# A change to a kernel

A Trainium2 kernel in raw Bass. Each change is traced through the code before it is run; then its result is given, and at the end why.

## The inputs

From the reference program:

~~~python
D_MODEL = 2048
BATCH = 1
SEQ = 256
DEPTH = 1
N_MIXERS = 3
EXPAND = 2
D_INNER = EXPAND * D_MODEL
CHUNK = 128
A_GROUPS = 8
A_GROUP_DIM = D_INNER // A_GROUPS
B_GROUPS = 8
B_GROUP_DIM = D_INNER // B_GROUPS
POOL_WINDOWS = (2, 4, 8, 16)
C_GROUPS = len(POOL_WINDOWS)
C_GROUP_DIM = D_INNER // C_GROUPS
EPS = 1e-6
FOX_HEADS = 8
FOX_HD = 128
FOX_WIDTH = FOX_HEADS * FOX_HD
Q_BLOCK = 128
MLSTM_HEADS = 4
MLSTM_DQK = 128
MLSTM_DV = 256
MLSTM_QK_WIDTH = MLSTM_HEADS * MLSTM_DQK
MLSTM_V_WIDTH = MLSTM_HEADS * MLSTM_DV
MLSTM_CHUNK = 64
D_FF = 5632
CONV_W = 3
OFF_FQ = 0
OFF_FK = OFF_FQ + FOX_WIDTH
OFF_FV = OFF_FK + FOX_WIDTH
OFF_FF = OFF_FV + FOX_WIDTH
OFF_MQ = OFF_FF + FOX_HEADS
OFF_MK = OFF_MQ + MLSTM_QK_WIDTH
OFF_MV = OFF_MK + MLSTM_QK_WIDTH
OFF_MO = OFF_MV + MLSTM_V_WIDTH
OFF_MI = OFF_MO + MLSTM_V_WIDTH
OFF_MF = OFF_MI + MLSTM_HEADS
OFF_GA = OFF_MF + MLSTM_HEADS
OFF_GM = OFF_GA + D_MODEL
D_IN = OFF_GM + D_MODEL
_drawn_inputs = setup_inputs
def setup_inputs(seed=0):
    out = dict(first_inputs(seed))
    for name, value in second_inputs(seed + 1).items():
        if name != "x":
            out[name + "_2"] = value
    return out
def setup_inputs(seed=0):
    import zlib
    import numpy as np
    out = dict(_drawn_inputs(seed))
    spreads = {}
    factors = {'a_v_gain': 4.802,
     'q_norm_g_2': 3.874,
     'k_norm_g_2': 3.06,
     'm_i_bias_2': 64.0,
     'conv_b_2': 4.084}
    for name, (base, spread) in spreads.items():
        noise = np.random.default_rng([zlib.crc32(name.encode()), seed]).standard_normal(out[name].shape)
        drawn = base * np.exp(spread * noise) if base else spread * noise
        out[name] = __import__('jax').numpy.asarray(drawn.astype(out[name].dtype))
    for name, factor in factors.items():
        out[name] = (out[name] * factor).astype(out[name].dtype)
    return out
~~~

## The kernel

This version passes the check below. Parts that the changes do not touch are left out, as marked.

~~~python
import concourse.bass as bass
from concourse import mybir
import numpy as np
from collections import namedtuple
P = 128
S = 256
D = 2048
E = 4096
FF = 5632
KD, KE, KF = D // P, E // P, FF // P
GROUPS = 8
HEADS = 8
M_HEADS = 4
EPS = 1e-6
COLS = 512
ROWS_PER_CHUNK = 2
CHUNK = ROWS_PER_CHUNK * COLS
CHUNK_ROWS = ROWS_PER_CHUNK * P
RING = 4
# ... lines 20 to 24 left out
FQ, FK, FV, FG, MQ, MK, MV, MO, MI, MF, GA, GM, END = (
# ... lines 26 to 47 left out
PARAMS = {}
_n = 0
for _name, _w in (("a_norm", KD), ("norm1", KD), ("norm2", KD), ("b_s", GROUPS),
                  ("conv0", 2 * KF), ("conv1", 2 * KF), ("conv2", 2 * KF), ("conv_b", 2 * KF),
                  ("q_norm", 1), ("k_norm", 1), ("m_norm", 2 * M_HEADS), ("gate_bias", 16)):
# ... lines 53 to 62 stand in the diff
AM_SPLITS = (80, 82, 84, 86)
WIDE_STEPS = {
    "v": (((0, None), (1, None), (2, None), (3, None)),
# ... lines 66 to 79 left out
UG_FIRST = ((0, "C0"), (0, "C1"), 1, (0, "C2"), 5, (0, "C3"), (1, "C0"), 7, 6, (1, "C1"), (1, "C2"), (1, "C3"),
            3, 2, 4, (3, "C0"), (3, "C1"), (3, "C2"), (3, "C3"))
UG_ORDER = ((0, "C0"), (0, "C1"), (0, "C2"), (0, "C3"), (1, "C0"), 1, 5, (1, "C1"), (1, "C2"), (1, "C3"), 7, 6,
            (3, "C0"), (3, "C1"), 3, 2, 4, (3, "C2"), (3, "C3"))
UG_ITEMS = len(UG_ORDER)
# ... lines 85 to 105 stand in the diff
                _c += 1
SPREAD = ("ug", "vv", "side")
WIDE = tuple(WIDE_STEPS) + SPREAD
PLAIN = ("C0", "C1", "C2", "C3")
MIXED = (1, "C0", 5, 7, "C1", 6, 3, "C2", 4, 2, "C3")
MIXED_LATE = ("C0", 1, "C1", 5, 7, "C2", 6, 3, "C3", 4, 2)
Item = namedtuple("Item", "phase group product turn half row")
ITEMS, FIRST_ITEM = [], {}
for _name, _counts in PHASES:
    FIRST_ITEM[_name] = len(ITEMS)
    if _name == "ug":
        for _g in range(GROUPS):
            for _step in UG_ORDER if _g else UG_FIRST:
                if isinstance(_step, int):
                    ITEMS.append(Item("ug", _g, _step, UG_TURN, None, None))
                else:
                    _turn, _k = _step[0], int(_step[1][1])
                    ITEMS.append(Item("ug", _g, 0, _turn, _k // 2, 2 * _turn + _k % 2))
        continue
    if _name in MID_ORDER:
        for _g, _order in enumerate(MID_ORDER[_name]):
            for _step in _order:
                if isinstance(_step, int):
                    ITEMS.append(Item(_name, _g, _step, MID_TURN, None, None))
                else:
                    _turn, _k = _step[0], int(_step[1][1])
# ... lines 132 to 136 left out
    for _g, _steps in enumerate(WIDE_STEPS[_name]):
        for _turn, _by_products in _steps:
            for _what in (PLAIN if _by_products is None else MIXED_LATE if _name in ("gm1", "out2") else MIXED):
                if _what in PLAIN:
                    _k = int(_what[1])
# ... lines 142 to 147 left out
    return not item.product or item.phase in SPREAD and item.product in (3, 2)
CHUNK_ITEMS = [n for n, item in enumerate(ITEMS) if in_ring(item)]
CHUNK_COUNT = {n: c for c, n in enumerate(CHUNK_ITEMS)}
QUADS = [(item.phase, item.group, item.turn) for item in ITEMS if item.product == 1]
GROUPS_BY_PRODUCTS = list(dict.fromkeys(quad[:2] for quad in QUADS))
B11, B12, B22, B21 = range(4)
PRODUCT_OF = {1: B11, 5: B11, 7: B12, 6: B11, 3: B22, 4: B11, 2: B21}
NEXT_IN_PLACE = {7: B11, 3: B12, 4: B22, 2: B21}
UG_NEXT_IN_PLACE = {7: B12, 4: B11}
# ... lines 157 to 159 left out
ONE_BANK = {1: 1, 5: 1, 7: 1, 6: 1}
RESULT_OF = {2: 0, 4: 1, 3: 2}
GAIN_AT = {FIRST_ITEM["ug"] + (-24, -8, 29, 48, 67, 86, 105, 124)[i]: i for i in range(GROUPS)}
# ... lines 163 to 169 stand in the diff
             FIRST_ITEM["out1"] + 5: ("out1", B11), FIRST_ITEM["out1"] + 6: ("out1", B12),
             FIRST_ITEM["out1"] + 8: ("out1", B22), FIRST_ITEM["out1"] + 10: ("out1", B21),
             FIRST_ITEM["down"] + 10: ("down", B11), FIRST_ITEM["down"] + 11: ("down", B12),
             FIRST_ITEM["down"] + 13: ("down", B22), FIRST_ITEM["down"] + 14: ("down", B21),
             FIRST_ITEM["gm0"] - 4: ("gm0", B11), FIRST_ITEM["gm0"] - 3: ("gm0", B12),
# ... lines 175 to 188 left out
def quad_of(item):
    return QUADS.index((item.phase, item.group, item.turn))
# ... lines 191 to 195 left out
    return (UG_NEXT_IN_PLACE if item.phase in SPREAD else NEXT_IN_PLACE).get(item.product)
def block_row(q, b):
    phase, g, turn = QUADS[q]
    return chunk_in_stream(phase, g, 1 if b in (B12, B22) else 0, 2 * turn + (1 if b in (B22, B21) else 0))
def loads_of_block(q, b):
    return sum(phase not in SPREAD or b in (B11, B12) for phase, _, _ in QUADS[:q + 1])
def spread_quads(q):
    return sum(phase in SPREAD for phase, _, _ in QUADS[:q + 1])
def mid_quads(phase, g):
    return sum(name in MID_ORDER and (FIRST_ITEM[name], group) < (FIRST_ITEM[phase], g) for name, group, _ in QUADS)
def item_at_slot(phase, c):
    return FIRST_ITEM[phase] + SLOTS[phase].index(c)
def own_banks(phase, g):
    if phase in ("ug", "vv"):
        return UG_OWN_BANK
    if phase == "side":
# ... lines 212 to 219 stand in the diff
    return SUM_TURNS[{"gm1": "gm0", "ug": "v", "side": "vv"}.get(phase, phase)].index(turn)
def sums_ahead(phase):
    return sum(len(turns) for name, turns in SUM_TURNS.items() if FIRST_ITEM[name] < FIRST_ITEM[phase])
def own_ahead(phase, g=0):
    return sum((FIRST_ITEM[name], group) < (FIRST_ITEM[phase], g) for name, group in GROUPS_BY_PRODUCTS)
# ... lines 225 to 229 left out
    return max(n for n, item in enumerate(ITEMS) if (item.phase, item.group) == (phase, g) and
               banks_of(item) & {2 * half, 2 * half + 1})
# ... lines 232 to 241 left out
    if phase in WIDE:
# ... lines 243 to 252 left out
        self.engine, self.sem, self.done = engine, sem, 0
# ... lines 254 to 257 left out
def build(nc, x, x_tokens, stream, w_s, params, gain_rows, final_rows, gate_w, identity, consts, out):
# ... lines 259 to 266 left out
    def sb(name, region, offset, shape, dt=F32):
        return nc.alloc_sbuf_tensor_at(name, shape, dt, offset=at[region] + int(offset))
    raw = sb("raw", "ring", 0, [P, RING, CHUNK])
# ... lines 270 to 338 left out
    ga = sb("ga", "y", 48 * kib, [P, 4, 2, COLS])
    GA_PLACE = (2, 3, 0, 1)
    mid_sums = Sums(sb, "mid", [("y", 48 * kib)], [("y", 52 * kib)], ("y", 0), ("y", 4 * kib))
# ... lines 342 to 349 stand in the diff
    z_sq = sb("z_sq", "y", 84 * kib, [P, 2, COLS])
    hm_sq = sb("hm_sq", "y", 80 * kib, [P, 2, S])
    hm_pair = [sb(f"hm{k}", "y", (84 + 2 * k) * kib, [P, 2, S]) for k in range(2)]
# ... lines 353 to 355 left out
    tiny = 93 * kib
    gz = sb("gz", "y", tiny, [P, 2, 16])
    gn = sb("gn", "y", tiny + 128, [P, 2, 16])
    gl = sb("gl", "y", tiny + 256, [P, 2, 16])
    gr = sb("gr", "y", tiny + 736, [P, 2, 32])
    head_pick = sb("head_pick", "y", tiny + 992, [64, 16])
    ones_r = sb("ones_r", "y", tiny + 1088, [64, P], F32R)
    fold = sb("fold", "y", tiny + 1696, [32, 16])
    b_cum = sb("b_cum", "y", tiny + 512, [P, 2, M_HEADS])
    col = sb("col", "y", tiny + 544, [P, 16])
    q_ss = sb("q_ss", "y", tiny + 608, [P, 8])
    q_ms = sb("q_ms", "y", tiny + 640, [P, 8])
    q_rstd = sb("q_rstd", "y", tiny + 672, [P, 8])
    q_factor = sb("q_factor", "y", tiny + 704, [P, 8])
    hm_ss = sb("hm_ss", "y", tiny + 1600, [P, 2])
    m_ms = sb("m_ms", "y", tiny + 1632, [P, 2])
    m_rstd = sb("m_rstd", "y", tiny + 1664, [P, 2])
    gw_raw = sb("gw_raw", "mix", 0, [P, KD * 16])
    gw_both = sb("gw_both", "mix", kib, [P, KD, 2, 16], F32R)
# ... lines 375 to 405 left out
    def wide(phase, g):
        if phase in MID_ORDER:
            return mid_wide[phase, g]
        return gated[g] if phase == "ug" else by_phase[phase]
# ... lines 410 to 423 left out
    scale = sb("scale", "small", tail + 224, [P, 2])
    scale_half = sb("scale_half", "small", tail + 256, [P, 2])
# ... lines 426 to 428 left out
    def param(name, k=0, n=1):
        a, _ = PARAMS[name]
# ... lines 431 to 434 left out
    X, SV = XS[:, 0:2, :], XS[:, 2:4, :]
# ... lines 436 to 446 left out
    sem = Sems()
    raw_full = [sem[f"raw_full{i}"] for i in range(RING)]
    block_full = [sem[f"block_full{b}"] for b in range(4)]
    hi_ready, lo_ready, mm_done = sem["hi_ready"], sem["lo_ready"], sem["mm_done"]
# ... lines 451 to 461 left out
    with block:
        @block.sync
        def _(sp):
            sp.dma_start(raw[:, 0, half_chunk(0)], stream[0][:, half_chunk(0)]).then_inc(sem["first_half_in"], 16)
            sp.dma_start(raw[:, 0, half_chunk(1)], stream[0][:, half_chunk(1)]).then_inc(raw_full[0], 16)
            load_x(sp, 1)
            for c in (1, 2, 3):
                sp.dma_start(raw[:, c, :], stream[stream_of(ITEMS[c])]).then_inc(raw_full[c], 16)
                load_x(sp, 1 + c)
            sp.dma_start(par[:, KD:N_PARAMS], params[:, KD:N_PARAMS]).then_inc(sem["params_in"], 16)
            def load_block(q, b):
                phase, g, _ = QUADS[q]
                sp.dma_start(wide(phase, g).blocks[buffer_of(q, b)][:], stream[block_row(q, b)]).then_inc(block_full[b], 16)
            for n, item in enumerate(ITEMS):
                if next_in_place(item) is not None and quad_of(item) + 1 < len(QUADS):
                    q = quad_of(item)
                    if QUADS[q + 1][0] == item.phase:
                        sp.wait_ge(lo_ready, n + 1)
                        load_block(q + 1, next_in_place(item))
# ... lines 481 to 494 stand in the diff
                        sp.wait_ge(sem["am_lo_ready"], 4)
                    if phase == "out2" and b in (B22, B21):
                        sp.wait_ge(group_read[1], group_of("pa1", 1)[2])
                    if phase == "out1" and b in (B11, B12):
                        sp.wait_ge(sem["sv_ready"], GROUPS)
                    if phase == "out1" and b == B22:
                        sp.wait_ge(sem["sv_read"], GROUPS)
                    if phase == "out1" and b == B21:
                        sp.wait_ge(sem["y_ready"], GROUPS)
                    load_block(QUADS.index((phase, of[0], MID_TURN)) if of else quads_ahead(phase), b)
                if n in GAIN_AT:
                    i = GAIN_AT[n]
                    if i == 0:
                        sp.wait_ge(sem["in_lo_ready"], 6)
                    if i >= 2:
                        sp.wait_ge(sem["sv_read"], i - 1)
                    sp.dma_start(gain_row[:, i % 2, :], gain_rows[i]).then_inc(sem[f"gain_in{i % 2}"], 16)
            sp.wait_ge(sem["out_ready"], 1)
            sp.dma_start(out[:, 0, col_block(3)], xw[:, 0, col_block(3)]).then_inc(sem["stored"], 16)
            sp.wait_ge(sem["out_ready"], 3)
            sp.dma_start(out[:, 1, last_half(1)], xw[:, 1, last_half(1)]).then_inc(sem["stored"], 16)
            sp.wait_ge(sem["stored"], 16 * 6)
        @block.tensor
        def _(pe):
# ... lines 519 to 534 left out
            def features(a_both, quads=None, before=0):
                def chunk(buf, slot, k, last):
                    if quads and k % 2 == 0:
                        pe.wait_ge(sem[quads], before + k // 2 + 1)
                    blocks = [(b, j) for b in range(4) for j in range(ROWS_PER_CHUNK)]
# ... lines 540 to 556 left out
            def one(phase, g, k, chunk):
                buf, end, read = group_of(phase, g)
# ... lines 559 to 575 left out
            def opens(item, bank):
                key = (item.phase, item.group, bank)
                new = key not in opened
                if new:
                    opened.add(key)
                    _, _, read = group_of(item.phase, 2 * item.group + bank // 2)
# ... lines 582 to 784 left out
                    pe.wait_ge(sem["m_scaled"], n - 3)
# ... lines 786 to 790 left out
                blocks_turned(wide("side", n // 2).half[n % 2]).then_inc(sem["qk_turned"], 1)
            def scores(n):
# ... lines 793 to 802 left out
                for a, w, t in TILES:
                    to = X[:, n // HEADS, a:a + w]
# ... lines 805 to 816 left out
            def values(n):
# ... lines 818 to 823 left out
                    pe.wait_ge(sem["m_values_read"], n - HEADS)
# ... lines 825 to 833 left out
                ins.then_inc(sem["head_ready"], 1)
            def m_turned(m):
                pe.wait_ge(sem["hm_scaled"], m + 1)
                pe.wait_ge(sem["probs_t_ready"], min(ALL_HEADS, HEADS + m + 2))
# ... lines 838 to 843 left out
            for n in range(items_of("side")):
                c = SLOTS["side"][n]
                at_item = FIRST_ITEM["side"] + n
                item = ITEMS[at_item]
                pe.wait_ge(lo_ready, at_item + 1)
                step = wide_product if item.product else wide_chunk
# ... lines 850 to 862 stand in the diff
                n, step = divmod(c - HEAD_AT, 4)
                if step == 0 and 0 <= n < ALL_HEADS:
                    scores(n)
                if step == 3 and 0 <= n < ALL_HEADS:
                    transposes(n)
                if step == 0 and 0 <= n - 1 < ALL_HEADS:
# ... lines 869 to 878 left out
            for p in range(2):
                gm, pa, pm = f"gm{p}", f"pa{p}", f"pm{p}"
                for n in range(items_of(gm)):
                    at_item = FIRST_ITEM[gm] + n
                    item = ITEMS[at_item]
                    pe.wait_ge(lo_ready, at_item + 1)
# ... lines 885 to 940 left out
            for n in range(items_of("down")):
                at_item = FIRST_ITEM["down"] + n
                item = ITEMS[at_item]
                pe.wait_ge(lo_ready, at_item + 1)
# ... lines 945 to 956 left out
        def _(act):
            activation = nc.scalar.activation
            steps = Steps(act, sem["act_step"])
            def high_of_chunk(n):
                item = ITEMS[n]
                if not in_ring(item):
                    b, q = PRODUCT_OF[item.product], quad_of(item)
# ... lines 964 to 970 stand in the diff
                else:
                    c = CHUNK_COUNT[n]
                    of = raw[:, c % RING, :]
                    act.wait_ge(raw_full[c % RING], 16 * (c // RING + 1))
                if n >= RING:
                    act.wait_ge(mm_done, n - RING + 1)
                activation(w_hi[:, n % RING, :], of[:], ACT.Copy).then_inc(hi_ready, 1)
# ... lines 978 to 981 left out
            def done(phase, g):
                buf, end, read = group_of(phase, g)
                act.wait_ge(mm_done, end)
                return G[buf], group_read[buf], read
            def by_token(to, product, func, by):
                for t in range(2):
                    ins = activation(to[:, t, :], product[:, t, :], func, scale=by[:, t:t + 1])
                return ins
# ... lines 990 to 1059 left out
            def v_taken(q):
                product, read, _ = done("v", q)
# ... lines 1062 to 1120 left out
            def u_gelu(i):
                _, end, read = group_of("ug", 2 * i)
                act.wait_ge(group_read[0], read)
                by_token(gated[i].act, gated[i].act, ACT.Gelu_apprx_tanh, scale).then_inc(sem["u_act_ready"], 1)
            def gate_t(i):
                _, end, read = group_of("ug", 2 * i + 1)
# ... lines 1127 to 1163 left out
            for n in range(items_of("out1")):
                split("out1", n)
                if n == 0:
                    act.wait_ge(lo_ready, FIRST_ITEM["out1"])
# ... lines 1168 to 1180 left out
            def mid_copies(at_item):
                item = ITEMS[at_item]
                phase, g, p = item.phase, item.group, item.product
                if p not in (1, 5, 7):
# ... lines 1185 to 1192 stand in the diff
            def half_result(phase, n):
                buf, _, read = group_of(phase, n)
                act.wait_ge(group_read[buf], read)
                return wide(phase, n // 2).half[n % 2]
            def vv_out(n):
                if n == 0:
                    act.wait_ge(sem["scale_ready"], 2)
                by_token(vv[:, :, col_block(n)], half_result("vv", n), ACT.Copy, scale).then_inc(sem["vv_out"], 1)
            def gate_a_tanh(n):
                by_token(ga[:, GA_PLACE[n - 8]], half_result("side", n), ACT.Tanh, scale_half).then_inc(sem["ga_ready"], 1)
            for n in range(items_of("vv")):
# ... lines 1204 to 1206 left out
                if c == 0:
                    act.wait_ge(lo_ready, FIRST_ITEM["vv"])
# ... lines 1209 to 1214 left out
                if c in (1, 2, 4, 5):
                    squares(2 + c // 3, (c - 1) % 3)
                if c in (14, 16, 30):
# ... lines 1218 to 1223 stand in the diff
                    continue
                sums_high("gm0", c - 96)
                if c == 0:
                    vv_out(3)
# ... lines 1228 to 1242 stand in the diff
                    n = QK_T_AT.index(c)
                    act.wait_ge(sem["qk_turned"], n + 1)
                    gain = (q_gain[:, 0:1], param("k_norm"))[n % 2] if n < 4 else 1.0
                    activation(qk[:, QK_TILE[n]:QK_TILE[n] + 4, :], TR, ACT.Copy, scale=gain).then_inc(sem["qk_ready"], 1)
                if c in (55, 63):
# ... lines 1248 to 1263 stand in the diff
                    if n:
                        act.wait_ge(sem["probs_t_psum"], n)
                    for a, w, t in TILES:
# ... lines 1267 to 1271 left out
                if step == 3 and 0 <= n < ALL_HEADS:
                    act.wait_ge(sem["probs_t_psum"], n + 1)
                    if n:
                        act.wait_ge(sem["head_ready"], n)
                    activation(probs_t[:], PT[:, 0:384], ACT.Copy).then_inc(sem["probs_t_ready"], 1)
                if step == 0 and 0 <= n - 1 < ALL_HEADS:
                    n -= 1
                    act.wait_ge(sem["head_ready"], n + 1)
                    if n < HEADS:
                        activation(am[:, n, :], OUT[:, 0:S], ACT.Copy).then_inc(sem["fox_read"], 1)
# ... lines 1282 to 1287 left out
                if c in AM_SPLITS:
                    q = AM_SPLITS.index(c)
                    act.wait_ge(sem["m_done"], M_HEADS)
                    activation(am_hi[:, 4 * q:4 * q + 4, :], am[:, 4 * q:4 * q + 4, :],
                               ACT.Copy).then_inc(sem["am_hi_ready"], 1)
            def merged_high(i):
                act.wait_ge(sem["merged_turned"], i + 1)
                activation(g_hi[:, 4 * i:4 * i + 4, :], TR, ACT.Copy, scale=0.5).then_inc(sem["merged_hi_ready"], 1)
            for p in range(2):
# ... lines 1297 to 1304 stand in the diff
                for n in range(8):
                    split(pa, n)
                    if n in (1, 3):
                        h = n // 2
                        act.wait_ge(group_read[h], group_of(gm, h)[2])
                        by_token(gate_m[h], gate_m[h], ACT.Tanh, scale_half).then_inc(sem["gate_m_ready"], 1)
# ... lines 1311 to 1326 left out
            def take_low(i, g):
                buf, end, _ = group_of("up", 2 * i + g)
# ... lines 1329 to 1380 left out
        def _(dve):
# ... lines 1382 to 1384 left out
            def low_of_chunk(n):
                item = ITEMS[n]
                if not in_ring(item):
                    of = wide(item.phase, item.group).blocks[buffer_of(quad_of(item), PRODUCT_OF[item.product])][:]
                else:
                    of = raw[:, CHUNK_COUNT[n] % RING, :]
                dve.wait_ge(hi_ready, n + 1)
                v.tensor_tensor(w_lo[:, n % RING, :], of, w_hi[:, n % RING, :].bitcast(F32),
                                ALU.subtract).then_inc(lo_ready, 1)
            def block_sum(item, to, a, b):
                to, a, b = (wide(item.phase, item.group).blocks[buffer_of(quad_of(item), k)] for k in (to, a, b))
                v.tensor_tensor(to[:], a[:], b[:], ALU.add).then_inc(sem["block_sums"], 1)
            def block_sums(n):
                item, before = ITEMS[n], ITEMS[n - 1]
                if item.product == 1:
                    q = quad_of(item)
                    dve.wait_ge(block_full[B11], 16 * loads_of_block(q, B11))
# ... lines 1402 to 1407 stand in the diff
                    q = quad_of(before)
                    dve.wait_ge(block_full[B22], 16 * loads_of_block(q, B22))
                    dve.wait_ge(sem["block_sums"], sums_made(q, 5))
                    block_sum(before, B12, B22, B12)
                elif item.product == 5:
                    dve.wait_ge(lo_ready, n + 1)
                    block_sum(item, B11, B22, B11)
                elif item.product == 6:
                    dve.wait_ge(block_full[B21], 16 * loads_of_block(quad_of(item), B21))
                    dve.wait_ge(lo_ready, n + 1)
# ... lines 1418 to 1423 left out
            def done(phase, g):
                buf, end, read = group_of(phase, g)
                dve.wait_ge(mm_done, end)
                return G[buf], group_read[buf], read
            def low(to, of, hi, count, value, after):
                dve.wait_ge(sem[count], value)
                return v.tensor_tensor(to, of, hi.bitcast(F32), ALU.subtract).then_inc(sem[after], 1)
# ... lines 1431 to 1478 left out
            def own_products(phase, n):
                p1, u_a, u_b = by_phase[phase].p1, by_phase[phase].u_a, by_phase[phase].u_b
                for name, g in GROUPS_BY_PRODUCTS:
                    if name != phase:
                        continue
                    after = n - product_item(phase, g, last_by_products(phase, g), 6)
# ... lines 1485 to 1498 left out
            def v_result(q):
                half = q % 2
# ... lines 1501 to 1614 left out
            def added(phase, q, of):
                product, read, value = done(phase, q)
# ... lines 1617 to 1626 left out
            def add_products(phase, n, to):
                p1, u_a, u_b = by_phase[phase].p1, by_phase[phase].u_a, by_phase[phase].u_b
                for g in range(2):
                    n0, n1 = col_block(2 * g), col_block(2 * g + 1)
                    at_6 = product_item(phase, g, last_by_products(phase, g), 6)
                    after = n - at_6
# ... lines 1633 to 1672 left out
            def mid_own_products(phase, n):
                for name, g in GROUPS_BY_PRODUCTS:
                    if name != phase:
                        continue
                    of, at_6 = wide(phase, g), product_item(phase, g, MID_TURN, 6)
                    after = n - at_6
                    if after == 0:
                        dve.wait_ge(sem["p1_ready"], own_ahead(phase, g) + 1)
                        dve.wait_ge(mm_done, at_6 + 1)
                        link(v.tensor_tensor(of.u_a, of.p1, XS[:, own_banks(phase, g)[6], :], ALU.subtract))
                    if after == 1:
                        dve.wait_ge(sem["own_copied"], 2 * mid_quads(phase, g) + 2)
# ... lines 1685 to 1691 stand in the diff
                    for h in range(2):
                        if name == phase and n == half_end(phase, g, h):
                            buf, end, _ = group_of(phase, 2 * g + h)
                            half = wide(phase, g).half[h]
                            dve.wait_ge(mm_done, end)
                            dve.wait_ge(sem["own_read"], own_ahead(phase, g) + 1)
                            v.tensor_tensor(half[:], G[h], half[:], ALU.subtract if h else ALU.add).then_inc(group_read[h], 1)
            for n in range(items_of("vv")):
# ... lines 1700 to 1714 left out
                if c == 9:
                    dve.wait_ge(sem["rstd_ready"], 3)
                    v.tensor_tensor(scale[:], n_rstd[:, 0:2], n_rstd[:, 2:4], ALU.mult).then_inc(sem["scale_ready"], 1)
                    dve.wait_ge(sem["scale_ready"], 2)
                    v.tensor_scalar(scale_half[:], scale[:], 0.5, None, ALU.mult).then_inc(sem["scales_ready"], 1)
# ... lines 1720 to 1723 left out
            def row(n):
                to, rows = head_row[n % 2], rows_split[:].bitcast(F32)
                v.tensor_scalar(to[:, 0:P], rows[:, 0:P], head_pick[:, n:n + 1], None, ALU.mult)
                v.tensor_scalar(to[:, P:P + S], rows, head_pick[:, n:n + 1], None, ALU.mult).then_inc(sem["head_row_ready"], 1)
            for n in range(items_of("side")):
# ... lines 1729 to 1732 left out
                if c is None:
                    continue
                if c == 0:
# ... lines 1736 to 1752 stand in the diff
                    v.tensor_copy(b_cum[:], cum[:, :, 8:12])
                    v.tensor_copy(gr[:, :, 12:16], gz[:, :, 12:16])
                    v.tensor_tensor(gr[:, :, 8:12], gz[:, :, 12:16], cum[:, :, 8:12],
                                    ALU.subtract).then_inc(sem["gr_ready"], 1)
# ... lines 1757 to 1771 stand in the diff
                    link(v.tensor_reduce(q_ss[:], z_sq[:].rearrange("p t (h d) -> p (t h) d", d=P), AXIS.X, ALU.add))
                    for t in range(2):
                        at_q = slice(4 * t, 4 * t + 4)
                        ins = v.tensor_scalar(q_ms[:, at_q], q_ss[:, at_q], scale_sq[:, t:t + 1], 1.0 / P, ALU.mult, ALU.mult)
                    link(ins)
                    v.tensor_scalar(q_ms[:], q_ms[:], EPS, None, ALU.add).then_inc(sem["q_ms_ready"], 1)
                if c - 2 in Q_SQUARES_AT:
                    n = Q_SQUARES_AT.index(c - 2)
                    dve.wait_ge(sem["q_rstd_ready"], n + 1)
                    if n:
                        dve.wait_ge(sem["q_scaled"], n)
                    for t in range(2):
                        at_q = slice(4 * t, 4 * t + 4)
                        ins = v.tensor_scalar(q_factor[:, at_q], q_rstd[:, at_q], scale[:, t:t + 1], None, ALU.mult)
                    link(ins)
                    by_head = wide("side", n // 2).half[n % 2][:].rearrange("p t (h d) -> p (t h) d", d=P)
                    v.tensor_tensor(by_head, by_head, q_factor[:].unsqueeze(2).broadcast_to([P, 8, P]),
                                    ALU.mult).then_inc(sem["q_scaled"], 1)
                n, step = divmod(c - HEAD_AT, 4)
                if step == 0 and 0 <= n < ALL_HEADS:
# ... lines 1792 to 1795 left out
                    for a, w, t in TILES:
                        ins = v.tensor_tensor_reduce(logits[:, a:a + w], X[:, 0, a:a + w], mask[:, S - w:S],
                                                     scale=1.0, scalar=-3e38, op0=ALU.add, op1=ALU.max,
# ... lines 1799 to 1810 left out
                if step == 1 and 0 <= n < ALL_HEADS:
# ... lines 1812 to 1814 left out
                    else:
                        for a, w, t in TILES:
                            ins = v.tensor_tensor_reduce(probs[:, a:a + w], X[:, 1, a:a + w], probs[:, a:a + w],
                                                         scale=float(P) ** -0.5, scalar=0.0, op0=ALU.mult,
# ... lines 1819 to 1828 left out
                if step == 0 and 0 <= m < M_HEADS:
                    dve.wait_ge(sem["hm_sq_ready"], m + 1)
                    buf, _, read = group_of("side", 6 + m // 2)
# ... lines 1832 to 1836 left out
                        sem["m_values_read"], 1)
# ... lines 1838 to 1842 left out
                    dve.wait_ge(sem["m_values_read"], m + 1)
# ... lines 1844 to 1870 left out
            def a_projected(p, h):
                product, read_a, read = done(f"pa{p}", h)
# ... lines 1873 to 1875 left out
            def m_projected(p, h):
                dve.wait_ge(sem["gate_m_ready"], 2 * p + h + 1)
                product, read_m, read = done(f"pm{p}", h)
# ... lines 1879 to 1927 left out
            def scaled(i, g):
                buf, end, read = group_of("up", 2 * i + g)
# ... lines 1930 to 1935 left out
            def conv_taps(i, g, to):
# ... lines 1937 to 1944 left out
                after = sem[("cg_ready", "cv_ready")[g]]
# ... lines 1946 to 2011 left out
        def _(pool):
            p = nc.gpsimd
            def rstd(to, of, count, value, after):
                pool.wait_ge(sem[count], value)
# ... lines 2016 to 2022 stand in the diff
                if item.product == 1:
                    pool.wait_ge(sem["block_sums"], sums_made(q, 5))
                else:
                    pool.wait_ge(lo_ready, n + 1)
                p.dma_start(wide(item.phase, item.group).blocks[to][:], stream[block_row(q, b)], accum_op=ALU.add).then_inc(
                    sem[f"block_added{product}"], 16)
            pool.wait_ge(sem["minus_half_ready"], 1)
            for n in range(1, FIRST_ITEM["end"]):
                add_block(n)
                if n == FIRST_ITEM["v"] + 18:
                    rstd(n_rstd[:, 0:2], n_ms[:, 0:2], "ms_ready", 1, "rstd_ready")
                if n == FIRST_ITEM["ug"] + 6:
                    rstd(v_stat[:, 4:6], v_stat[:, 2:4], "v_ms_ready", 1, "v_rstd_ready")
                if n == FIRST_ITEM["vv"] + 13:
# ... lines 2037 to 2043 stand in the diff
                        rstd(m_rstd[:], m_ms[:], "m_ms_ready", m + 1, "m_rstd_ready")
                if n == FIRST_ITEM["up"]:
                    rstd(n_rstd[:, 0:2], n_ms[:, 0:2], "ms_ready", 4, "rstd_ready")
# ... lines 2047 to 2050 left out
def lay_out(i):
# ... lines 2052 to 2055 left out
    ga, gm = chunks_of(w2[:, GA:GM]), chunks_of(w2[:, GM:END])
# ... lines 2057 to 2110 left out
~~~

## The check

Each version is built for the chip and then run in the instruction-level simulator with its race detector on. The run must end, and the outputs must be finite and agree with the reference within bounds. A version can fail by a data race, a semaphore race, a deadlock, NaN or inf, wrong values, a read of memory that it has not written, or a refusal by the build. The simulator fills memory that was never written with NaN and refuses most reads of bytes that still belong to an earlier tile.

## Change 1, to the kernel above

~~~diff
--- before.py
+++ after.py
@@ -53,10 +53,10 @@
     PARAMS[_name] = (_n, _n + _w)
     _n += _w
 N_PARAMS = _n
-HEAD_AT = 22
+HEAD_AT = 24
 ALL_HEADS = HEADS + M_HEADS
-QK_T_AT = (17, 19, 33, 35, 47, 49)
-Q_SQUARES_AT = (14, 16, 30, 32)
+QK_T_AT = (19, 21, 35, 37, 51, 53)
+Q_SQUARES_AT = (15, 16, 31, 32)
 QK_TILE = (0, 8, 4, 12, 16, 20)
 WARM_UP = 17
 X_PARTS = ((0, 2), (2, 4), (4, 8), (8, 12), (12, 16))
@@ -85,21 +85,20 @@
 UG_HALF_ENDS = (16, 18)
 MID_TURN = 0
 MID_PAIRED = ((1, "C0"), (1, "C1"), (1, "C2"), (1, "C3"), (2, "C0"), 1, 5, (2, "C1"), (2, "C2"), (2, "C3"), 7, 6,
-              (3, "C0"), (3, "C1"), 3, 2, 4, (3, "C2"), (3, "C3"))
-MID_SINGLE = ((1, "C0"), (1, "C1"), (1, "C2"), (1, "C3"), (2, "C0"), 1, (2, "C1"), 5, (2, "C2"), (2, "C3"), 7,
-              (3, "C0"), 6, (3, "C1"), 3, 2, 4, (3, "C2"), (3, "C3"))
+              (3, "C0"), (3, "C1"), 2, 3, 4, (3, "C2"), (3, "C3"))
+MID_SINGLE = ((1, "C0"), (1, "C1"), (2, "C0"), (2, "C1"), (3, "C0"), (3, "C1"), (1, "C2"), 1, (1, "C3"), 5,
+              (2, "C2"), (2, "C3"), 7, (3, "C2"), 6, 2, 3, 4, (3, "C3"))
 MID_PLAIN = tuple((_t, f"C{2 * _h + _k}") for _h in range(2) for _t in range(4) for _k in range(2))
 MID_ORDER = {"vv": (MID_PAIRED,) * 2,
-             "side": (MID_PAIRED, MID_SINGLE, MID_SINGLE, MID_PLAIN, MID_SINGLE, MID_SINGLE)}
-MID_HALF_ENDS = (16, 18)
-NO_SLOT = (5, 10, 14)
+             "side": (MID_PAIRED, MID_SINGLE, MID_SINGLE, MID_PLAIN, MID_SINGLE, MID_PLAIN)}
+NO_SLOT = {MID_PAIRED: (5, 10, 14), MID_SINGLE: (9, 15, 17), MID_PLAIN: ()}
 SLOTS = {}
 for _name, _orders in MID_ORDER.items():
     SLOTS[_name] = []
     for _g, _order in enumerate(_orders):
         _c = 16 * _g
         for _k in range(len(_order)):
-            if len(_order) > 16 and _k in NO_SLOT:
+            if _k in NO_SLOT[_order]:
                 SLOTS[_name].append(None)
             else:
                 SLOTS[_name].append(_c)
@@ -163,7 +162,6 @@
 BLOCKS_AT = {FIRST_ITEM["vv"] - 5: ("vv", B11), FIRST_ITEM["vv"] - 4: ("vv", B12),
              FIRST_ITEM["side"] - 3: ("side", B12), FIRST_ITEM["side"] - 2: ("side", B11),
              FIRST_ITEM["side"] + 66: ("side", B11, 4), FIRST_ITEM["side"] + 67: ("side", B12, 4),
-             FIRST_ITEM["side"] + 88: ("side", B11, 5), FIRST_ITEM["side"] + 89: ("side", B12, 5),
              FIRST_ITEM["ug"] - 6: ("ug", B11), FIRST_ITEM["ug"] - 5: ("ug", B12),
              FIRST_ITEM["v"] + 8: ("v", B11), FIRST_ITEM["v"] + 9: ("v", B12),
              FIRST_ITEM["v"] + 10: ("v", B22), FIRST_ITEM["v"] + 12: ("v", B21),
@@ -212,8 +210,8 @@
         return ONE_BANK if g else TWO_BANKS
     return OWN_BANK
 def sums_made(q, p):
-    ahead = sum(1 if phase in SPREAD else 4 for phase, _, _ in QUADS[:q])
-    return ahead + {5: 1, 7: 2, 6: 3, 4: 4}[p]
+    ahead = sum(1 if phase == "ug" else 2 if phase in MID_ORDER else 4 for phase, _, _ in QUADS[:q])
+    return ahead + ({5: 1, 4: 2} if QUADS[q][0] in MID_ORDER else {5: 1, 7: 2, 6: 3, 4: 4})[p]
 def buffer_of(q, b):
     return b if b == B21 or QUADS[q][0] in SPREAD else (b + q - quads_ahead(QUADS[q][0])) % 3
 def sum_slot(phase, turn):
@@ -342,8 +340,7 @@
     mid_wide = {}
     for name, phase, groups, blocks, halves in (
             ("mv", "vv", (0, 1), (8, 12), (40, 44)), ("mq", "side", (0,), (8, 12), (40, 44)),
-            ("mk", "side", (1, 2), (56, 60), (40, 44)), ("ma", "side", (4,), (8, 12), (56, 60)),
-            ("mb", "side", (5,), (32, 36), (40, 44))):
+            ("mk", "side", (1, 2), (56, 60), (40, 44)), ("ma", "side", (4,), (8, 12), (56, 60))):
         made = Mid(sb, name, blocks, halves, mid_sums)
         mid_wide.update({(phase, g): made for g in groups})
     am = sb("am", "y", 64 * kib, [P, KD, S])
@@ -481,14 +478,14 @@
                 if in_ring(item) and CHUNK_COUNT[n] + RING < len(CHUNK_ITEMS):
                     c = CHUNK_COUNT[n] + RING
                     sp.wait_ge(lo_ready, n + 1)
+                    if item.phase in MID_ORDER and item.product == 2:
+                        sp.wait_ge(sem["block_sums"], sums_made(quad_of(item), 4))
                     sp.dma_start(raw[:, c % RING, :], stream[stream_of(ITEMS[CHUNK_ITEMS[c]])]).then_inc(
                         raw_full[c % RING], 16)
                 if n in BLOCKS_AT:
                     phase, b, *of = BLOCKS_AT[n]
                     if phase == "side" and of == [4]:
                         sp.wait_ge(sem["scores_read"], HEADS)
-                    if phase == "side" and of == [5]:
-                        sp.wait_ge(sem["head_ready"], ALL_HEADS)
                     if phase == "down":
                         sp.wait_ge(sem["f_lo_ready"], UP_TURNS)
                     if phase == "gm0":
@@ -850,13 +847,13 @@
                 step(item, norm_mid.hi, norm_mid.lo, at_item % RING).then_inc(mm_done, 1)
                 if c is None:
                     continue
-                if c == 1:
+                if c == 2:
                     gate_logits()
-                if c == 2:
+                if c == 3:
                     gates_by_token()
-                if c == 6:
+                if c == 8:
                     running_sums()
-                if c == 8:
+                if c == 10:
                     gate_rows()
                 if c in QK_T_AT:
                     qk_turned(QK_T_AT.index(c))
@@ -964,7 +961,7 @@
                     of = wide(item.phase, item.group).blocks[buffer_of(q, b)]
                     if item.product in (1, 3, 2):
                         act.wait_ge(block_full[b], 16 * loads_of_block(q, b))
-                    elif item.phase in SPREAD and item.product != 5:
+                    elif item.phase in SPREAD and item.product != 5 and not (item.phase in MID_ORDER and item.product == 4):
                         act.wait_ge(sem[f"block_added{item.product}"], 16 * spread_quads(q))
                     else:
                         act.wait_ge(sem["block_sums"], sums_made(q, item.product))
@@ -1185,8 +1182,6 @@
                     return
                 if p in (1, 5) and (phase, g) in (("vv", 1), ("side", 0)):
                     act.wait_ge(sem["vv_out"], (1 if p == 1 else 2) + (2 if phase == "side" else 0))
-                if p == 1 and (phase, g) == ("side", 5):
-                    act.wait_ge(sem["m_values_read"], M_HEADS)
                 act.wait_ge(mm_done, at_item + 1)
                 to = {1: wide(phase, g).p1, 5: wide(phase, g).p5, 7: wide(phase, g).p7}[p]
                 activation(to, XS[:, own_banks(phase, g)[p], :], ACT.Copy).then_inc(sem["p1_ready" if p == 1 else "own_copied"], 1)
@@ -1218,6 +1213,14 @@
                     vv_out((14, 16, 30).index(c))
             for n in range(items_of("side")):
                 c = SLOTS["side"][n]
+                if c in Q_SQUARES_AT:
+                    k = Q_SQUARES_AT.index(c)
+                    if k:
+                        act.wait_ge(sem["q_ms_ready"], k)
+                    activation(z_sq[:], half_result("side", k)[:], ACT.Square).then_inc(sem["z_sq_ready"], 1)
+                if c in (47, 48):
+                    half = half_result("side", c - 43)
+                    by_token(half, half, ACT.Copy, scale).then_inc(sem["m_scaled"], 1)
                 split("side", n)
                 mid_copies(FIRST_ITEM["side"] + n)
                 if c is None:
@@ -1228,15 +1231,15 @@
                 if c == 0:
                     act.wait_ge(sem["gw_in"], 16)
                     activation(gw_both[:, :, 0, :], gw_raw[:].rearrange("p (a b) -> p a b", b=16), ACT.Copy).then_inc(sem["gw_hi_ready"], 1)
-                if c == 1:
+                if c == 2:
                     act.wait_ge(sem["gate_z_ready"], 1)
                     activation(gate_z[:].rearrange("p a b -> p (a b)"), OUT[0:32, :], ACT.Copy).then_inc(sem["gate_z_read"], 1)
                     activation(ones_r[:], ones[0:64, :], ACT.Copy).then_inc(sem["ones_r_ready"], 1)
-                if c == 3:
+                if c == 4:
                     act.wait_ge(sem["gn_ready"], 1)
                     steps.link(activation(gl[:], gn[:], ACT.Exp))
                     activation(gl[:], gl[:], ACT.Ln, bias=1.0).then_inc(sem["ln_ready"], 1)
-                if c == 8:
+                if c == 10:
                     act.wait_ge(sem["rows_t_ready"], 1)
                     activation(rows_split[0:32, :], OUT[0:32, 0:S], ACT.Copy).then_inc(sem["rows_hi_ready"], 1)
                 if c in QK_T_AT:
@@ -1248,16 +1251,12 @@
                     n = c // 8
                     product, read, _ = done("side", n)
                     by_token(mo[:, :, col_block(n - 6)], product, ACT.Tanh, scale_half).then_inc(read, 1)
-                if c in (46, 48):
-                    half = half_result("side", c // 2 - 19)
-                    by_token(half, half, ACT.Copy, scale).then_inc(sem["m_scaled"], 1)
-                if c in (78, 80, 94):
-                    gate_a_tanh({78: 8, 80: 9, 94: 10}[c])
-                if c in Q_SQUARES_AT:
-                    n = Q_SQUARES_AT.index(c)
-                    if n:
-                        act.wait_ge(sem["q_ms_ready"], n)
-                    activation(z_sq[:], half_result("side", n)[:], ACT.Square).then_inc(sem["z_sq_ready"], 1)
+                if c in (87, 95):
+                    n = c // 8
+                    product, read, _ = done("side", n)
+                    by_token(ga[:, GA_PLACE[n - 8]], product, ACT.Tanh, scale_half).then_inc(read, 1)
+                if c in (79, 80):
+                    gate_a_tanh(c - 71)
                 n, step = divmod(c - HEAD_AT, 4)
                 if step == 1 and 0 <= n < ALL_HEADS:
                     act.wait_ge(sem["max_ready"], n + 1)
@@ -1297,8 +1296,6 @@
                 gm, pa, pm = f"gm{p}", f"pa{p}", f"pm{p}"
                 for n in range(items_of(gm)):
                     split(gm, n)
-                    if p == 0 and n == 0:
-                        gate_a_tanh(11)
                     if p and n == 1:
                         merged_high(1)
                     first_product(gm, FIRST_ITEM[gm] + n)
@@ -1402,6 +1399,10 @@
                     dve.wait_ge(block_full[B12], 16 * loads_of_block(q, B12))
                     dve.wait_ge(lo_ready, n + 1)
                     block_sum(item, B11, B12, B11)
+                elif item.phase in MID_ORDER and item.product == 2:
+                    dve.wait_ge(lo_ready, n + 1)
+                    to = wide(item.phase, item.group).blocks[B11]
+                    v.tensor_tensor(to[:], to[:], raw[:, CHUNK_COUNT[n] % RING, :], ALU.add).then_inc(sem["block_sums"], 1)
                 elif item.phase in SPREAD:
                     return
                 elif before.product == 1:
@@ -1685,7 +1686,6 @@
                         link(v.tensor_tensor(of.p7, of.p7, of.u_a, ALU.add))
                     if after == 2:
                         link(v.tensor_tensor(of.u_a, of.p5, of.u_a, ALU.add))
-                    if after == 3:
                         v.tensor_tensor(of.p5, of.p5, of.p7, ALU.add).then_inc(sem["own_read"], 1)
             def mid_results(phase, n):
                 for name, g in GROUPS_BY_PRODUCTS:
@@ -1736,17 +1736,17 @@
                     v.tensor_tensor(fold[:], ident[0:32, 0:16], ident[0:32, 16:32], ALU.add).then_inc(sem["fold_ready"], 1)
                     low(gw_both[:, :, 1, :], gw_raw[:].rearrange("p (a b) -> p a b", b=16), gw_both[:, :, 0, :],
                         "gw_hi_ready", 1, "gw_ready")
-                if c == 2:
+                if c == 3:
                     dve.wait_ge(sem["gz_ready"], 1)
                     for t in range(2):
                         ins = v.scalar_tensor_tensor(gz[:, t, :], PT[:, t * 16:(t + 1) * 16], scale[:, t:t + 1],
                                                      param("gate_bias", 0, 16), ALU.mult, ALU.add)
                     link(ins)
                     v.scalar_tensor_tensor(gn[:], gz[:], -1.0, gz[:], ALU.mult, ALU.min).then_inc(sem["gn_ready"], 1)
-                if c == 5:
+                if c == 6:
                     dve.wait_ge(sem["ln_ready"], 1)
                     v.scalar_tensor_tensor(gl[:], gz[:], 0.0, gl[:], ALU.min, ALU.subtract).then_inc(sem["gl_ready"], 1)
-                if c == 7:
+                if c == 9:
                     dve.wait_ge(sem["cum_ready"], 1)
                     cum = OUT[:, 0:32].rearrange("p (t c) -> p t c", t=2)
                     v.tensor_scalar(gr[:, :, 0:8], cum[:, :, 0:8], -1.0, None, ALU.mult)
@@ -1757,15 +1757,15 @@
                 if c == 3:
                     v.memset(gr[:, :, 16:32], 0.0)
                     v.tensor_tensor(head_pick[:], ident[0:64, 0:16], ident[0:64, 32:48], ALU.add)
-                if c == 8:
+                if c == 10:
                     low(rows_split[32:64, :], OUT[0:32, 0:S], rows_split[0:32, :], "rows_hi_ready", 1, "rows_ready")
-                if c == 10:
+                if c == 12:
                     dve.wait_ge(sem["rows_ready"], 1)
                     dve.wait_ge(sem["late_in"], 16)
                     row(0)
                     row(1)
-                if c - 1 in Q_SQUARES_AT:
-                    n = Q_SQUARES_AT.index(c - 1)
+                if c in Q_SQUARES_AT:
+                    n = Q_SQUARES_AT.index(c)
                     dve.wait_ge(sem["z_sq_ready"], n + 1)
                     if n:
                         dve.wait_ge(sem["q_rstd_ready"], n)
@@ -2016,7 +2016,7 @@
                 p.tensor_tensor(to, of, minus_half[:, 0:of.shape[1]], ALU.pow).then_inc(sem[after], 1)
             def add_block(n):
                 item = ITEMS[n]
-                if item.phase not in SPREAD or item.product not in (1, 5, 6):
+                if item.phase not in SPREAD or item.product not in ((1, 5, 6) if item.phase == "ug" else (1, 5)):
                     return
                 q = quad_of(item)
                 product, to, b = {1: (7, B12, B22), 5: (6, B11, B22), 6: (4, B11, B21)}[item.product]
@@ -2037,7 +2037,7 @@
                     rstd(n_rstd[:, 0:2], n_ms[:, 0:2], "ms_ready", 2, "rstd_ready")
                     rstd(n_rstd[:, 2:4], n_ms[:, 2:4], "ms_ready", 3, "rstd_ready")
                 for k in range(4):
-                    if n == item_at_slot("side", Q_SQUARES_AT[k] + 1) + RING:
+                    if n == item_at_slot("side", Q_SQUARES_AT[k]) + RING:
                         rstd(q_rstd[:], q_ms[:], "q_ms_ready", k + 1, "q_rstd_ready")
                 for m in range(M_HEADS):
                     if n == item_at_slot("side", HEAD_AT + 4 * (HEADS + 1 + m)) + RING:
~~~

### Trace

1. Hunks in order.
   - Head and transpose slots move: `HEAD_AT` 24, `QK_T_AT`, `Q_SQUARES_AT`.
   - Mid orders: product 2 goes before 3, `MID_SINGLE` is rearranged, side group 5 becomes `MID_PLAIN`, and `NO_SLOT` is keyed by order.
   - `BLOCKS_AT` drops the group 5 loads.
   - `sums_made` counts two sums per mid quad.
   - `mb` is removed from `mid_wide`.
   - SP waits for `block_sums` before reloading a product 2 ring slot, and loses the `head_ready` wait.
   - PE gate steps move later.
   - ACT product 4 waits on `block_sums`. One `m_values_read` wait is dropped. Squares and `m_scaled` move ahead of `split`, and gates 10 and 11 are read straight from PSUM.
   - DVE adds the raw B21 chunk to B11. `own_read` comes one item earlier, and the gate slots shift.
   - Pool makes no product 6 accumulate for mid phases, and its rstd slots shift.

2. Orders. `MID_SINGLE` holds turn 1 C0..C3, turn 2 C0..C3, turn 3 C0..C3 and seven products: 19 entries. `NO_SLOT` (9, 15, 17) leaves 16 slots, and (5, 10, 14) does the same for paired. Plain has 16 entries and none removed. Slots 0..95 of `side` are therefore all present, and every `item_at_slot` lookup succeeds. Group starts are 0, 19, 38, 57, 73 and 92.

3. Does the sum count agree? A mid quad increments `block_sums` at product 1 and at product 2. `sums_made` gives 2 per mid quad ahead and offsets 5:1, 4:2. Mid products 7 and 6 still use `block_added7` and `block_added6`, so the missing keys 7 and 6 are never looked up for mid. A `ug` quad makes one sum and counts one. Six mid quads give 12 ahead of later phases, which matches.

4. Is `block_added4` now short? ACT waits `16 * spread_quads(q)`, which would count mid quads if they preceded `ug`. The Pool's `ms_ready` values run 1 in `v`, 2 and 3 in `vv`, 4 in `up`, and its `ug` step sits between `v` and `vv`. `sum_slot` also pairs `ug` with `v`. So `ug` comes first, its counts cover only `ug`, and mid product 4 no longer waits there. Closed.

5. The new DVE add reads `raw[:, CHUNK_COUNT[n] % RING, :]` and writes B11 at product 2. The raw bytes have landed, since `lo_ready` n+1 follows `hi_ready`, which follows `raw_full`. B11 was last read for product 6, an earlier item, and ACT's read is covered by `hi_ready`. The accumulate by DMA into B11 is waited for through `block_added6`. The reader, ACT at product 4, waits `sums_made(q, 4)`. The slot reload waits the same count. The next B11 load waits `lo_ready` of product 4. Both operands are SBUF tensors of one chunk shape, legal on DVE. DVE makes the sum right after product 2's low part, before it needs the high part of 3 or 4, so no cycle forms.

6. Own products. In single order product 6 stands at 14, so `after == 2` falls at 16. `half_end` for half 0 is at product 4, index 17, and half 1 ends at 18. `own_read` is therefore raised first. The two additions at `after == 2` are separated by `link`, as the chained ones before them are.

7. Squares. At c = 15 (item 18) ACT needs `group_read` for half 0, which DVE raises at item 16. At c = 16 (item 19) it needs `q_ms_ready` 1, which DVE makes at c = 15 after `z_sq_ready` 1. Pool serves rstd at items 22 and 23, before group 1's first product at 26. DVE scales at c = 17 and 18, and PE turns at 19 and 21. Group 1: c = 31 and 32 (items 37 and 38), Pool at 41 and 42, group 2's product 1 at 45, turns at 35 and 37. Group 2: `m_scaled` at 47 and 48, turns at 51 and 53. No engine waits on its own later work.

8. Are halves at 40 and 44 KiB overwritten early by the next group? ACT passes `qk_turned` 4 at c = 37 before it copies group 2's product 5 (index 9, after slot 40). The group 0 to group 1 hand-over is likewise closed at c = 21.

9. Heads. Head 4 comes at 40 after turns at 35 and 37, and head 8 at 56 after 51 and 53: the same distances as before. Head 11 scores at 68 and DVE reads `X[:, 1]` at 69. Group 4's product 1, also in XS, is at 71. Before, that product sat between slots 68 and 69 with its read at 67, so the distance does not shrink. The PE wait for that bank stands in lines left out. The last m rstd is tied to slot 72, ahead of `AM_SPLITS` at 80. The removed `m_values_read` wait guarded a group 5 copy that no longer exists.

10. Gates. The chain is PE 2, ACT 2, PE 3, DVE 3, ACT 4, DVE 6, PE 8, DVE 9, PE 10, ACT and DVE 10, DVE 12. Each step follows its producer.

11. Direct gates. At c = 87 and 95, `n` is 10 and 11, ending the plain halves as 55 and 63 do. ACT reads PSUM and writes `ga` places 0 and 1, at 48..56 KiB, where the mid sums lay. ACT passed `group_read` for halves 8 and 9 at 79 and 80, after DVE's group 4 work, so that overwrite is ordered. The semaphore raised is `read`, replacing the DVE release that the by-products path made.

12. `ga_ready` now reaches 2 instead of 4. Does a consumer wait for more? `a_projected` continues in lines left out, so the printed lines do not show such a wait. The order itself holds without it: `pa` matmuls need ACT's later high parts and the G banks released after these reads, and `a_projected` begins with `done`. A hidden wait for 3 or 4 would hang.

13. Weighing. The riskiest new access is the raw-to-B11 add; it is closed by `sp.wait_ge(sem["block_sums"], sums_made(quad_of(item), 4))` and ACT's matching wait. The open risk is the lower `ga_ready` total, which only unseen lines could turn into a hang. The printed lines support a forecast that the version passes.

Verdict before the run: it passes the check (chance of passing: 60 in 100).

### Result

The version failed with a data race.

~~~text
RaceCondition: Single-core race (core 0)
WRITE(q_rstd_143) without proper synchronization with prior op READ(q_rstd_143) which is DVE instruction #714, but this WRITE is only synchronized with DVE instructions through #712.
Prior Instruction I-17873 : DVE TensorScalarPtr wait:S[q_rstd_ready]>=1 out=[dt.float32@q_factor_144_set:[[8, 128], [1, 4]]] in=[dt.float32@q_rstd_143_set:[[8, 128], [1, 4]], dt.float32@scale_240_set:[[2, 128], [1, 1]]] op0=AluOpType.mult reverse0=False op1=AluOpType.bypass reverse1=False apply_transpose=False is_tensor_scalar_addr=False is_scalar_tensor_tensor=False is_tensor_tensor_scan=False negate_second_output=False 
Current Instruction I-20092 :  PL TensorTensor wait:S[q_ms_ready]>=2 out=[dt.float32@q_rstd_143_set:[[8, 128], [1, 8]]] in=[dt.float32@q_ms_142_set:[[8, 128], [1, 8]], dt.float32@minus_half_233_set:[[8, 128], [1, 8]]] op=AluOpType.pow  update:S[q_rstd_ready]++1
~~~

## Why change 1 failed

Another version passed the same check. Against the failing version:

~~~diff
--- before.py
+++ after.py
@@ -362,7 +362,7 @@
     col = sb("col", "y", tiny + 544, [P, 16])
     q_ss = sb("q_ss", "y", tiny + 608, [P, 8])
     q_ms = sb("q_ms", "y", tiny + 640, [P, 8])
-    q_rstd = sb("q_rstd", "y", tiny + 672, [P, 8])
+    q_rstd = sb("q_rstd", "y", tiny + 1792, [P, 2, 8])
     q_factor = sb("q_factor", "y", tiny + 704, [P, 8])
     hm_ss = sb("hm_ss", "y", tiny + 1600, [P, 2])
     m_ms = sb("m_ms", "y", tiny + 1632, [P, 2])
@@ -1782,7 +1782,7 @@
                         dve.wait_ge(sem["q_scaled"], n)
                     for t in range(2):
                         at_q = slice(4 * t, 4 * t + 4)
-                        ins = v.tensor_scalar(q_factor[:, at_q], q_rstd[:, at_q], scale[:, t:t + 1], None, ALU.mult)
+                        ins = v.tensor_scalar(q_factor[:, at_q], q_rstd[:, n % 2, at_q], scale[:, t:t + 1], None, ALU.mult)
                     link(ins)
                     by_head = wide("side", n // 2).half[n % 2][:].rearrange("p t (h d) -> p (t h) d", d=P)
                     v.tensor_tensor(by_head, by_head, q_factor[:].unsqueeze(2).broadcast_to([P, 8, P]),
@@ -2038,7 +2038,7 @@
                     rstd(n_rstd[:, 2:4], n_ms[:, 2:4], "ms_ready", 3, "rstd_ready")
                 for k in range(4):
                     if n == item_at_slot("side", Q_SQUARES_AT[k]) + RING:
-                        rstd(q_rstd[:], q_ms[:], "q_ms_ready", k + 1, "q_rstd_ready")
+                        rstd(q_rstd[:, k % 2, :], q_ms[:], "q_ms_ready", k + 1, "q_rstd_ready")
                 for m in range(M_HEADS):
                     if n == item_at_slot("side", HEAD_AT + 4 * (HEADS + 1 + m)) + RING:
                         rstd(m_rstd[:], m_ms[:], "m_ms_ready", m + 1, "m_rstd_ready")
~~~

The fault is an unordered overwrite of `q_rstd`, which has a single copy. DVE now makes its mean squares at `if c in Q_SQUARES_AT` with (15, 16, 31, 32), and reads `q_rstd` at `if c - 2 in Q_SQUARES_AT`, slots 17, 18, 33 and 34. At slot 16 DVE therefore raises `q_ms_ready` to 2 before its slot 17 reads for half 0. Pool's second `rstd` waits only for `q_ms_ready` 2, then overwrites `q_rstd`. The blamed read waits `q_rstd_ready` 1 and the write waits `q_ms_ready` 2, as the message prints.

In the starting kernel the mean squares came at slots 15, 17, 31 and 33 and the reads at 16, 18, 32 and 34. `q_ms_ready` 2 followed the first reads on DVE, so the same wait ordered them. Slots 32 and 33 now repeat the fault for k = 3 (likely; not run).

The repair gives `q_rstd` two rows, `k % 2` and `n % 2`, at a new place. Row 0 is rewritten only after `q_ms_ready` 3 at slot 31, after the slot 17 reads. This is a cure.

The rule comes from the message; the Trainium skill's architecture overview calls unsynchronised concurrent access a real hazard. A chip could scale half 0 by half 1's factors (not run).

The trace in hindsight. Step 7 went wrong. It wrote "DVE makes at c = 15 after `z_sq_ready` 1", put Pool's rstd at items 22 and 23, and had "DVE scales at c = 17 and 18", then closed with "No engine waits on its own later work". That tests for deadlock only. It assumed without checking that a reordered chain still protects its single buffers.

Writing DVE's order out, mean square 0 at 15, mean square 1 at 16, read 0 at 17, read 1 at 18, would have shown it: `pool.wait_ge(sem[count], value)` with `q_ms_ready` 2 is met before read 0. The wait `dve.wait_ge(sem["q_rstd_ready"], n)` protects `q_ms` against Pool's read, not `q_rstd` against Pool's write. Pool's next accumulate is at item 26, so it adds no order at items 22 and 23.

Step 12 raised `ga_ready` reaching 2 as a possible hang. The passing version keeps that total and ends, so this is no fault. Step 9 was also wrong to say "the same distances as before" for head 8: it stood at slot 54 after turns at 47 and 49, so its gaps shrank from 7 and 5 slots to 5 and 3. The passing version keeps these slots, so this did not cause the failure.

To carry over. When a change of slots lets a producer start its second round before the consumer has read the first, check for every single-copy buffer in the chain that the wait before the overwrite covers the last read, as an increment on that read or on a later compute instruction of its engine does.
